# A change to a kernel

A Trainium2 kernel in raw Bass. Each change is traced through the code before it is run; then its result is given, and at the end why.

## The inputs

From the reference program:

~~~python
D_MODEL = 1024
BATCH = 1
SEQ = 1024
DEPTH = 1
GRID_W = 64
N_MIXERS = 3
HEAD_DIM = 64
D_FF = 4 * D_MODEL
D_PLE = 256
NA_HEADS = D_MODEL // HEAD_DIM
NA_KH_MAX = 8
NA_KW = 16
GQA_HEADS = D_MODEL // HEAD_DIM
GQA_KV_HEADS = GQA_HEADS // 4
GQA_GROUP = GQA_HEADS // GQA_KV_HEADS
Q_BLOCK = 128
ROPE_THETA = 10000.0
ML_HEADS = 8
ML_DV = D_MODEL // ML_HEADS
ML_DQK = ML_DV // 2
ML_CHUNK = 64
N_A = (DEPTH + N_MIXERS - 1) // N_MIXERS
N_B = (DEPTH + N_MIXERS - 2) // N_MIXERS
N_C = DEPTH // N_MIXERS
DN_ALPHA = (2 * DEPTH) ** 0.25
DN_BETA = (8 * DEPTH) ** -0.25
EPS = 1e-6
kernel_name = 'hybrid_natten_gqa_mlstm_encoder'
~~~

The reference program's inputs, by name, type and shape:

~~~text
x: float32 [1, 1024, 1024]
p: float32 [1, 1, 1024, 256]
na_w_qkv: float32 [1, 1024, 3072]
na_rpb: float32 [1, 16, 15, 31]
na_w_o: float32 [1, 1024, 1024]
gq_w_qkv: float32 [0, 1024, 1536]
gq_q_norm: float32 [0, 64]
gq_k_norm: float32 [0, 64]
gq_w_o: float32 [0, 1024, 1024]
ml_w_in: float32 [0, 1024, 3104]
ml_b_gates: float32 [0, 32]
ml_norm_g: float32 [0, 1024]
ml_w_o: float32 [0, 1024, 1024]
ln1_g: float32 [1, 1024]
ln1_b: float32 [1, 1024]
w_ff1: float32 [1, 1024, 4096]
w_ff2: float32 [1, 4096, 1024]
ln2_g: float32 [1, 1024]
ln2_b: float32 [1, 1024]
w_ple_gate: float32 [1, 1024, 1024]
w_ple_proj: float32 [1, 256, 1024]
~~~

## The kernel

This version passes the check below. Parts that the changes do not touch are left out, as marked.

~~~python
from contextlib import ExitStack
import numpy as np
import concourse.bass as bass
from concourse import mybir
P = 128
D = 1024
T = 1024
HEAD = 64
HEADS = D // HEAD
PAIRS = HEADS // 2
GRID_W = 64
ROWS = T // GRID_W
KH, KW = 8, 16
GC = 8
GROUPS = T // P
KC = D // P
HALF = 512
# ... lines 18 to 29 left out
K_, Q_ = range(2)
W_COLUMN = {K_: D, Q_: 0}
# ... lines 32 to 36 left out
GROUP_MMS = KC * len(PASSES)
PAIR_GROUPS = 4
FILL = PAIR_GROUPS * GROUP_MMS
STEP_FILL = FILL // UNITS
LAG = 2
# ... lines 42 to 47 stand in the diff
QUARTER = GROUPS // 2
AHEAD_GROUPS = ((K_, 0, 2), (K_, 1, 3), (Q_, 0, 0))
AHEAD_PRODUCTS = GROUP_MMS * len(AHEAD_GROUPS)
KC2 = KC // 2
W_HIGHS, W_LOWS = 2, 4
HIGH_STEP = {K_: (13, 16), Q_: (5 + UNITS, 8 + UNITS)}
LOW_STEP = {K_: (14, 15, 17, 18), Q_: (6 + UNITS, 7 + UNITS, 9 + UNITS, 10 + UNITS)}
# ... lines 55 to 64 left out
LN_LOAD_STEP = (11, 13)
# ... lines 66 to 99 left out
def pieces_at(steps, g):
    return [(kind, jn, i) for jn in range(1, PAIRS) for kind in steps for i, step in enumerate(steps[kind])
# ... lines 102 to 109 left out
def build_program(nc, x, p, w_qkv, rpb, w_o, ln1_g, ln1_b, w_ff1, w_ff2, ln2_g, ln2_b, w_gate, w_proj, mask, out):
    with ExitStack() as ctx:
        S = Shared()
        S.raw_at = aligned(nc.sbuf_base)
        S.raw = ctx.enter_context(nc.sbuf_tensor("weight_raw", [P, 4, D], F32))
        S.ident = ctx.enter_context(nc.sbuf_tensor("identity", [P, P], F32))
        S.act_at = aligned(nc.sbuf_base)
        S.act = [ctx.enter_context(nc.sbuf_tensor(f"act_T_{n}", [P, KC, T], F32R)) for n in ("hi", "lo")]
        S.free_at = aligned(nc.sbuf_base)
        KB = 1024
        S.x1_tile = nc.alloc_sbuf_tensor_at("x1_tile", [P, 2, D], F32, offset=S.free_at + 96 * KB)
        S.gate_w = [[nc.alloc_sbuf_tensor_at(f"gate_w_{n}{i}", [P, D], F32R, offset=S.free_at + place * KB)
                     for i, place in enumerate(places)]
                    for n, places in (("hi", (80, 88, 64, 68)), ("lo", (84, 92, 76, 72)))]
        S.ps = [ctx.enter_context(nc.psum_tensor(f"bank{i}", [P, HALF], F32)) for i in range(8)]
        S.oT = nc.dram_tensor("attention_T", [PAIRS, P, T], F32).ap()
        S.v_parts = nc.dram_tensor("v_parts", [PAIRS, P, GROUPS, 2, 2, HEAD], F32)
        S.rpb_rows = nc.dram_tensor("rpb_rows", [GC, HEADS, DR, 3 * GC], F32).ap()
        S.k_first = nc.dram_tensor("first_k", [2, P, T], F32)
        S.q_first = nc.dram_tensor("first_q", [2, P, HALF], F32)
        S.rpb_stored = ctx.enter_context(nc.semaphore("rpb_rows_stored_and_mask_in"))
        S.raw_in, S.wo_in, S.ff_in = ([ctx.enter_context(nc.semaphore(f"{n}_raw_in{i}")) for i in range(4)]
                                      for n in ("qkv", "w_o", "mlp"))
        S.x1 = nc.dram_tensor("x_after_attention", [GROUPS, P, D], F32).ap()
        S.x1T = nc.dram_tensor("x1_transposed", [2, 2, P, KC // 2, HALF], F32).ap()
        S.gated = nc.dram_tensor("gate", [GROUPS, P, D], F32).ap()
        S.embedded = nc.dram_tensor("ple_embedding", [GROUPS, P, D], F32).ap()
        S.y0 = nc.dram_tensor("residual_and_ple", [GROUPS, P, D], F32).ap()
        S.hid = nc.dram_tensor("hidden_combinations", [len(PRODUCTS), UNITS1, P, HALF], F32).ap()
        S.out_stored = ctx.enter_context(nc.semaphore("out_stored"))
        S.embed_stored = [ctx.enter_context(nc.semaphore(f"embed_stored{i}")) for i in range(3)]
        S.wo_hi, S.wo_lo = (ctx.enter_context(nc.semaphore(f"{m}_then_w_o_{n}_done"))
                            for m, n in (("v_operand_sums", "hi"), ("v_block_summed", "lo")))
        S.x1_stored = [ctx.enter_context(nc.semaphore(f"x1_stored{i}")) for i in range(2)]
        S.x11 = nc.alloc_sbuf_tensor_at("x1_T_B11", [P, KC // 2, HALF], F32, offset=S.free_at + 56 * KB)[:, :, :]
        S.whole = [nc.alloc_sbuf_tensor_at(f"x1_T_whole{q}", [P, KC // 2, P], F32, offset=at)[:, :, :]
                   for q, at in enumerate((S.free_at + 120 * KB, S.free_at + 124 * KB - 128))]
        S.x1T_stored = ctx.enter_context(nc.semaphore("x1_T_stored"))
        S.y_full, S.y_free, S.x1_ready, S.x1_turned, S.x1_copied, S.x1_lo, S.gate_hi, S.gate_lo = (
            ctx.enter_context(nc.semaphore(n)) for n in ("y_full", "y_free", "x1_ready", "x1_turned", "x1_T_copied",
                                                         "x1_T_lo_done", "gate_w_hi_done", "gate_w_lo_done"))
        S.block = ctx.enter_context(nc.Block())
# ... lines 152 to 157 left out
def qkv_chunk(w_qkv, kind, offset):
    return bass.AP(w_qkv.tensor, w_qkv.offset + W_COLUMN[kind] + offset, [[3 * D, P], [P * 3 * D, KC], [1, P]])
# ... lines 160 to 172 left out
def load_rows(sp, S, slot, a, row, rows=1, cols=D, column=0):
# ... lines 174 to 228 left out
def broadcast_row(a):
    return bass.AP(a.tensor, a.offset, [[0, P], [1, D]])
# ... lines 231 to 238 left out
def layer_norm_finish(nc, dve, row, mv, gain, shift, chain, at, deviation, count, ready):
# ... lines 240 to 242 left out
    dve.wait_ge(deviation, count)
    nc.vector.reciprocal(mv[:, 4:5], mv[:, 3:4]).then_inc(chain, 1)
    dve.wait_ge(chain, at + 6)
    for h in range(2):
        cols = slice(h * HALF, (h + 1) * HALF)
        part = row[:, cols].rearrange("p (k t) -> p k t", t=P)
        nc.vector.scalar_tensor_tensor(out=part, in0=part, scalar=mv[:, 4:5], in1=shift[:, h * KC // 2:(h + 1) * KC // 2, :],
                                       op0=ALU.mult, op1=ALU.add).then_inc(ready, 1)
def attention(nc, S, x, w_qkv, rpb, mask, w_o, p, w_proj, ln_g, ln_b, w_gate):
    with ExitStack() as ctx:
        def sb(name, shape, dt=F32):
            return ctx.enter_context(nc.sbuf_tensor(name, shape, dt))
        def sem(name):
            return ctx.enter_context(nc.semaphore(name))
        pair_places = [aligned(nc.sbuf_base)]
        q_at = pair_places[0]
        q_st = sb("q_hi_lo", [P, 2, 2, T], F32R)
        k_st = []
        for n in ("hi", "lo"):
            pair_places.append(aligned(nc.sbuf_base))
            k_st.append(sb(f"k_{n}_twice", [P, 2, 2, T], F32R))
        second_at = [place + 2 * 4 * T for place in pair_places]
        embed_at = aligned(nc.sbuf_base)
        embed_out_tile = sb("embedding_place", [P, T])
        v_at = aligned(nc.sbuf_base)
        v_cat = sb("v_hi_lo", [P, 2, GROUPS, 2, 2, HEAD], F32R)
# ... lines 269 to 280 left out
        prob_at = aligned(nc.sbuf_base)
        prob = sb("probabilities", [P, 4, NB])
        pT = [sb(f"prob_T_{n}", [P, 4, NB], F32R) for n in ("hi", "lo")]
        o_low_at = aligned(nc.sbuf_base)
        o_low = sb("out_low_part", [P, 2, HALF])
        o_st = sb("out_T", [P, T])
# ... lines 287 to 297 left out
        k_doubled = sem("k_doubled")
        v_full = sem("v_full")
        v_hi = sem("v_hi_done")
        v_lo = sem("v_lo_done")
# ... lines 302 to 308 left out
        v_stored = ple_in = [sem(f"v_stored_then_ple_raw_in{i}") for i in range(V_COUNTS)]
# ... lines 310 to 325 left out
        o_lo = sem("attention_lo_done")
        y_full, y_free = S.y_full, S.y_free
        chain = sem("ln1_chain")
        deviation = sem("ln1_deviation")
        x1_ready, x1_stored = S.x1_ready, S.x1_stored
        chunk_in = [sem(f"chunk_in{k}") for k in range(4)]
        x_first_in, w_first_in = S.raw_in[3], S.raw_in[2]
        first_hi, first_lo = sem("first_w_v_hi_done"), sem("first_w_v_lo_done")
        first_step = sem("zeros_and_first_copy_done")
        ident_step = sem("identity_and_bias_place_step")
        x_turned = sem("x_turned")
        x_hi = sem("x_hi_done")
        x_lo = sem("x_lo_done")
        x3_sum = w_sums = recip_done
        block = S.block
        def at(name, shape, offset, dt=F32):
            return nc.alloc_sbuf_tensor_at(name, shape, dt, offset=offset)
        BLOCK = 4 * KC2 * HALF
        def raw_and_low(name, shape, offset):
# ... lines 345 to 351 stand in the diff
        x_sum3 = raw_and_low("x_sum3", [P, KC2, HALF], pair_places[2])
        x_sum42 = raw_and_low("x_sum42", [P, KC2, T], v_at)
        x_sum_hi = [at(f"x_sum_hi{i}", [P, KC2, HALF], pair_places[1] + i * BLOCK, F32R) for i in range(2)]
        w_v_hi = [at(f"w_v_hi{i}", [P, KC2, HALF], place, F32R) for i, place in enumerate((q_at + BLOCK, S.w_at))]
        w11, w12, w_sum3, w_sum1 = (raw_and_low(f"w_v{n}", [P, KC2, HALF], place) for n, place in
                                    (("11", S.raw_at), ("12", S.raw_at + BLOCK), ("_sum3", S.w_at + BLOCK),
                                     ("_sum1", pair_places[2] + BLOCK)))
        w_sum2, w_sum4, w22 = w11, w12, w_sum1
        w11_lo = at("w_v11_low", [P, KC2, HALF], pair_places[1], F32R)
        w_kq = [raw_and_low(f"first_w_{n}", [P, KC, P], place) for n, place in (("k", S.w_at + BLOCK), ("q", prob_at))]
        w_kq_hi = [at(f"first_w_{n}_hi", [P, KC, P], place + BLOCK // 2, F32R)
                   for n, place in (("k", S.w_at + BLOCK), ("q", prob_at))]
        v_first = [at(f"v_product1_{i}", [P, HALF], place)[:, :] for i, place in
                   enumerate([inner_at + 4 * HALF * i for i in range(QUARTER - 1)] + [score_at])]
        v_five = at("v_product5", [P, QUARTER, HALF], prob_at + BLOCK)
        v_one_six = at("v_products1_6", [P, QUARTER, HALF], prob_at)
        x_part = {1: lambda part, k: S.act[part][:, k, 0:HALF], 2: lambda part, k: S.act[part][:, KC2 + k, 0:HALF],
                  3: lambda part, k: S.act[part][:, KC2 + k, HALF:T],
                  5: lambda part, k: (x_sum_hi[0], x_sum1[1])[part][:, k, :],
                  6: lambda part, k: x_sum42[1][:, k, HALF:T] if part else x_sum_hi[1][:, k, :],
                  7: lambda part, k: (x_sum_hi[0], x_sum3[1])[part][:, k, :],
                  4: lambda part, k: x_sum42[1][:, k, 0:HALF] if part else x_sum_hi[1][:, k, :]}
        x_sum_raw = {5: lambda k: x_sum1[0][:, k, :], 6: lambda k: x_sum42[0][:, k, HALF:T],
                     7: lambda k: x_sum3[0][:, k, :], 4: lambda k: x_sum42[0][:, k, 0:HALF]}
        w_raw = {1: w11[0], 2: w12[0], 5: w_sum1[0], 6: w_sum2[0], 7: w_sum3[0], 3: w_sum4[0], 4: w22[0]}
        w5_lo = at("w_v_sum1_low", [P, KC2, HALF], prob_at + BLOCK, F32R)
        w6_lo = at("w_v_sum2_low", [P, KC2, HALF], prob_at, F32R)
# ... lines 379 to 381 left out
        def v_done(p, i):
            return QUARTER * V_PRODUCTS.index(p) + i + 1
# ... lines 384 to 387 left out
        def w_parts(p, k):
            return V_PARTS.index((p, k)) + 1
        def first_w_parts(kind, i):
            return V_PARTS.index((kind - 2, i)) + 1
# ... lines 392 to 405 stand in the diff
        KB = 1024
        wo_places = [pair_places[0], pair_places[1], pair_places[2], v_at, second_at[0], second_at[1]]
        wo_late = [at(f"w_o_{n + 2}", [P, 2, D], place, F32R) for n, place in enumerate(wo_places)]
        o_raw = at("attention_tile", [P, 2, KC, P], second_at[2])
        xin = at("x_tile", [P, 2, D], S.free_at + 112 * KB)
        o_part = [at(f"attention_tile_{n}", [P, 2, KC, P], place, F32R)
                  for n, place in (("hi", S.raw_at), ("lo", S.free_at + 104 * KB))]
        x1 = S.x1_tile
        stats, mv = sb("ln1_stats", [P, 2, 2, 6]), sb("ln1_mean_var", [P, 2, 8])
        act_raw = [at(f"act_places_{i}", [P, KC, T], S.act_at + 32 * KB * i) for i in range(2)]
# ... lines 416 to 419 left out
        gain, shift = (act_raw[i][:, :, T - P:T] for i in range(2))
# ... lines 421 to 433 left out
        def chunk_there(k):
            return chunk_in[k % 4], 16 if k < 2 else 32 if k < 4 else 48 if k < 6 else 64
        W_SUM_1, W_SUM_3, W_22 = (w_added, 16), (w_added, 32), (chunk_in[1], 64)
# ... lines 437 to 441 left out
        def v_source(n):
            i = n % QUARTER
            src = (v_first_bank(i), v_five[:, i, :], v_second_bank(i), v_first_bank(i))[n // QUARTER]
            return src.rearrange("p (e d) -> p e d", d=HEAD)
        def v_there(n):
            i = n % QUARTER
            return ((v_full, v_done(2, i)), (v_sum, QUARTER + i + 1), (v_sum, 2 * QUARTER + i + 1),
                    (v_full, v_done(4, i)))[n // QUARTER]
        def x_highs(k, t):
            return 1 if k == 0 else 2 * k + t
        def x_chunk(k, t):
            first, tiles = (0, GROUPS) if t is None else (t * (GROUPS // 2), GROUPS // 2)
            src = bass.AP(x.tensor, x.offset + first * P * D + k * P, [[D, P], [P * D, tiles], [1, P]])
# ... lines 455 to 461 left out
        def x_raw_dest(k, t):
            place = x_sum42[0][:, k - KC2, :] if k >= KC2 else x_sum3[0][:, k, :]
            return place.rearrange("p (g r c) -> p r g c", r=ROWS, c=GC)[:, t * 8:t * 8 + 8, :, :]
# ... lines 465 to 468 left out
        def w_block(row, c):
            return bass.AP(w_qkv.tensor, w_qkv.offset + V_COLUMN + row * KC2 * P * 3 * D + c * HALF,
                           [[3 * D, P], [P * 3 * D, KC2], [1, HALF]])
        w, w_hi, w_lo = S.w, S.w_hi, S.w_lo
        w_q_first = at("w_q_raw", [P, KC, P], S.w_at + BLOCK + BLOCK // 2)
        def w_source(kind, jn):
            if jn == 0:
                return w_q_first[:, :, :]
            return S.raw[:, kind + 1, :].rearrange("p (k n) -> p k n", k=KC)
        proj_ps, score_ps, tile_ps, out_ps = S.ps[0:2], S.ps[2:4], S.ps[4:6], S.ps[6:8]
        Q_SCALE = HEAD ** -0.5
# ... lines 480 to 487 left out
        def p_turns_at(s):
            return [n for n, at_step in enumerate(P_TURN_STEP) if at_step == s]
        def pT_part(buf, g, first, count):
            slot = (g + first) % 4
            base = buf[:, slot, (1 - first) * P:(2 - first) * P]
            return bass.AP(base.tensor, base.offset, [list(base.ap[0]), [NB - P, count], [1, P]])
        @block.sync
        def _(sp):
            def load_w(kind, offset):
                sp.dma_start(S.raw[:, kind + 1, :].rearrange("p (k n) -> p k n", k=KC),
                             qkv_chunk(w_qkv, kind, offset)).then_inc(S.raw_in[kind], 16)
            def load_bias(h, jn):
                for qr in range(ROWS):
# ... lines 501 to 504 left out
                    src = bass.AP(S.rpb_rows.tensor, start, [[HEADS * DR * 3 * GC, GC], [1, KH * 3 * GC]])
                    sp.dma_start(bias_in[qr * GC:(qr + 1) * GC, h, r0:r0 + KH, :].rearrange("p r w -> p (r w)"), src)\
                      .then_inc(bias_loaded[h], 16)
            def k_twice(par, jn):
                for h in range(2):
                    own, other = slice(HEAD * h, HEAD * (h + 1)), slice(HEAD * (1 - h), HEAD * (2 - h))
                    for part in range(2):
                        if h == 0 and part == 0:
                            sp.wait_ge(proj_free, 2 * PAIR_GROUPS * jn + (4 + 4))
                        sp.dma_start(k_st[part][other, par, h, :].bitcast(F32),
                                     k_st[part][own, par, h, :].bitcast(F32)).then_inc(k_doubled, 16)
            def load_w_v(k):
                return sp.dma_start((w11, w12)[k // KC2][0][:, k % KC2, :],
                                    bass.AP(w_qkv.tensor, w_qkv.offset + V_COLUMN + k * P * 3 * D,
                                            [[3 * D, P], [1, HALF]]))
            def load_w_block(place, row, c):
                return sp.dma_start(place[:, :, :], w_block(row, c))
            def load_first_w(kind, k, count):
                src = bass.AP(w_qkv.tensor, w_qkv.offset + W_COLUMN[kind] + k * P * 3 * D,
                              [[3 * D, P], [P * 3 * D, count], [1, P]])
                return sp.dma_start(w_kq[kind][0][:, k:k + count, :], src)
            def store_v(n):
                c, g = v_tile_of(n)
                row = 2 * 2 * HEAD
                sp.wait_ge(v_lo, n + 1)
# ... lines 530 to 536 stand in the diff
                             bass.AP(S.v_parts, jn * P * row, [[row, P], [1, row]])).then_inc(v_in[par], 16)
            for k in range(KC):
                if k >= 4:
                    sp.wait_ge(*chunk_there(k - 4))
                    sp.wait_ge(x_turned, x_turns(k - 4, 1))
                if k == 1:
                    sp.wait_ge(chunk_in[0], 16)
                if k == 0:
                    sp.dma_start(*x_chunk(k, 0)).then_inc(chunk_in[k], 16)
                    sp.dma_start(*x_chunk(k, 1)).then_inc(x_first_in, 16)
                else:
                    sp.dma_start(*x_chunk(k, None)).then_inc(second_in if k == 1 else chunk_in[k % 4], 16)
                load_w_v(k).then_inc(chunk_in[k % 4] if k else w_first_in, 16)
                if k == 1:
                    load_first_w(K_, 0, KC2).then_inc(S.raw_in[0], 16)
                if k == KC2:
                    load_first_w(K_, KC2, KC2).then_inc(S.raw_in[1], 16)
                if k == KC2 + 1:
                    load_w_block(w_sum1[0], 0, 1).then_inc(s1_sum, 16)
            sp.wait_ge(S.raw_in[1], 16)
            sp.wait_ge(x_turned, x_turns(KC2, 1))
            load_first_w(Q_, 0, KC).then_inc(S.raw_in[1], 16)
            sp.sem_inc(out_stored, 16)
            for c in range(GC):
                src = bass.AP(rpb.tensor, rpb.offset + KW - 1 - GC - c, [[DC, HEADS * DR], [1, 3 * GC]])
                sp.dma_start(S.rpb_rows[c].rearrange("h r w -> (h r) w"), src).then_inc(S.rpb_stored, 16)
            sp.dma_start(col_mask[:, :], mask).then_inc(S.rpb_stored, 16)
            sp.wait_ge(v_full, v_done(2, QUARTER - 1))
            load_w_block(w_sum4[0], 1, 0).then_inc(w_first_in, 16)
            sp.wait_ge(proj_full, 2)
            sp.wait_ge(chunk_in[0], 48)
            load_w_block(w_sum3[0], 0, 0).then_inc(chunk_in[0], 16)
            def store_first(e):
                kind, t, _ = AHEAD_GROUPS[e]
                sp.wait_ge(proj_free, 4 + 2 * (e + 1))
# ... lines 572 to 593 stand in the diff
            for n in range(QUARTER):
                store_v(n)
            sp.wait_ge(first_lo, w_parts(5, KC2 - 1))
# ... lines 597 to 619 stand in the diff
                store_v(n)
            for h in range(2):
                load_bias(h, 1)
            def next_w(kind, jn):
                sp.wait_ge(w_hi, high_count(kind, jn - 1))
# ... lines 625 to 629 left out
            def store_out(j):
                sp.wait_ge(out_done, 4 * j + (4 + 2))
                sp.dma_start(bass.AP(S.oT.tensor, j * P * T, [[T, P], [1, T]]), o_st[:, :]).then_inc(out_stored, 16)
            for j in range(LAST):
# ... lines 634 to 640 left out
                        load_rows(sp, S, k, w_proj, k * P).then_inc(ple_in[k], 16)
                if j:
                    load_bias(1, j + 1)
                    store_out(j - 1)
                sp.wait_ge(pv_done, UNITS * j + 3)
# ... lines 646 to 651 stand in the diff
                if j == LAST - 1:
                    sp.wait_ge(w_lo, low_count(Q_, LAST))
                    load_p(0)
                k_twice(1 - j % 2, j + 1)
# ... lines 656 to 664 left out
            for u in range(2 * GROUPS):
                t, half = divmod(u, 2)
                if u in LN_LOAD_STEP:
                    place, a = ((gain, ln_g), (shift, ln_b))[LN_LOAD_STEP.index(u)]
                    sp.wait_ge(proj_full, PAIR_GROUPS * PAIRS)
                    src = bass.AP(a.tensor, a.offset, [[0, P], [P, KC], [1, P]])
                    sp.dma_start(place, src).then_inc(ln_in, 16)
                if u in EARLY_LOAD_STEP:
                    i = EARLY_LOAD_STEP.index(u)
                    sp.wait_ge(out_stored, 16 * PAIRS)
                    sp.dma_start(early_raw(i)[:, 0:LAST, :], bass.AP(S.oT.tensor, i * P, [[T, P], [P * T, LAST], [1, P]]))\
# ... lines 676 to 688 left out
            for i in range(2):
                sp.dma_start(o_raw[:, i, 0:LAST, :],
                             bass.AP(S.oT.tensor, (2 + i) * P, [[T, P], [P * T, LAST], [1, P]])).then_inc(o_in[i], 16)
# ... lines 692 to 695 left out
            def load_attention(t, par):
                sp.wait_ge(o_lo, t + 1)
                sp.dma_start(o_raw[:, par, :, :], bass.AP(S.oT.tensor, t * P, [[T, P], [P * T, KC], [1, P]]))\
# ... lines 699 to 738 left out
        def _(pool):
# ... lines 740 to 744 left out
            def split(kind, jn, i):
                part = slice(i * KC // W_LOWS, (i + 1) * KC // W_LOWS)
# ... lines 747 to 765 left out
            def difference(out, a, b, count):
                nc.gpsimd.tensor_tensor(out, a, b, ALU.subtract).then_inc(count, 1)
            def add_w_block(place, row, c, nth):
                if nth:
                    pool.wait_ge(w_added, 16 * nth)
                nc.gpsimd.dma_start(place[:, :, :], w_block(row, c), accum_op=ALU.add).then_inc(w_added, 16)
# ... lines 772 to 782 left out
            pool.wait_ge(chunk_in[0], 64)
# ... lines 784 to 794 left out
            def wo_high(n, half):
                cols = slice(half * HALF, (half + 1) * HALF)
# ... lines 797 to 838 left out
        def _(act):
            def split(kind, jn, i):
                part = slice(i * KC // W_HIGHS, (i + 1) * KC // W_HIGHS)
                act.wait_ge(S.raw_in[kind], 16 * jn + 16 + (32 if kind == Q_ else 0))
                if jn:
                    act.wait_ge(proj_full, PAIR_GROUPS * (jn - 1) + 2 * (kind + 1))
                else:
                    act.wait_ge(v_full, v_done(3, QUARTER - 1))
                nc.scalar.activation(w[0][:, kind, part, :], w_source(kind, jn)[:, part, :], ACT.Copy).then_inc(w_hi, 1)
            def evac(jn, gi, h):
                par, kind, t = jn % 2, gi // 2, gi % 2
                dst, rows = (q_st if kind == Q_ else k_st[0]), slice(HEAD * h, HEAD * (h + 1))
                act.wait_ge(proj_full, PAIR_GROUPS * jn + (gi + 1))
                nc.scalar.activation(dst[rows, par, h, t * HALF:(t + 1) * HALF], proj_ps[gi % 2][rows, :],
                                     ACT.Copy, scale=Q_SCALE if kind == Q_ else 1.0).then_inc(proj_hi, 1)
            def w_v_high(p, k):
                if p in (1, 2):
                    chunk = k + KC2 * (p == 2)
                    act.wait_ge(*(chunk_there(chunk) if chunk else (w_first_in, 16)))
                else:
                    act.wait_ge(*{5: W_SUM_1, 6: (w_sum, w_summed(2, k)), 7: W_SUM_3,
                                  3: (w_sum, w_summed(4, k)), 4: W_22}[p])
                if V_PRODUCTS.index(p) >= 2:
                    act.wait_ge(v_full, v_done(V_PRODUCTS[V_PRODUCTS.index(p) - 2], QUARTER - 1))
                nc.scalar.activation(w_high(p)[:, k, :], w_raw[p][:, k, :], ACT.Copy, scale=-1.0 if p == 3 else 1.0)\
                    .then_inc(first_hi, 1)
            def x_sum_high(p, k):
                if p == 5:
                    act.wait_ge(t1_sum, x_turns(k, 1))
                    act.wait_ge(v_full, v_done(1, QUARTER - 1))
                elif p == 6:
                    act.wait_ge(v_operand_sum, operand(6, k))
                elif p == 7:
                    act.wait_ge(x3_sum, 2 * k + 2)
                    act.wait_ge(v_full, v_done(5, QUARTER - 1))
                else:
                    act.wait_ge(v_operand_sum, operand(4, k))
                    act.wait_ge(v_full, v_done(6, QUARTER - 1))
# ... lines 877 to 884 left out
            def first_w_high(kind, i):
                part = slice(i * KC2, (i + 1) * KC2)
                act.wait_ge(*(S.raw_in[1], 32) if kind == Q_ else (S.raw_in[i], 16))
                nc.scalar.activation(w_kq_hi[kind][:, part, :], w_kq[kind][0][:, part, :], ACT.Copy).then_inc(first_hi, 1)
            def first_evac(e):
                kind, _, bank = AHEAD_GROUPS[e]
                act.wait_ge(proj_full, e + 1)
                nc.scalar.activation(kq_place[e][:, 0, :], S.ps[bank][:, :], ACT.Copy,
                                     scale=Q_SCALE if kind == Q_ else 1.0).then_inc(proj_hi, 2)
            def v_copy(p, i):
                if p == 6:
                    act.wait_ge(v_sum, i + 1)
                else:
                    act.wait_ge(v_full, v_done(p, i))
                if p in (5, 6) and i == 2:
                    act.wait_ge(v_full, v_done(p, QUARTER - 1))
                out, bank = {1: (v_first[i], v_first_bank), 5: (v_five[:, i, :], v_second_bank),
                             6: (v_one_six[:, i, :], v_first_bank)}[p]
# ... lines 903 to 909 stand in the diff
                act.wait_ge(x_turned, 2 * k + t + 1)
                nc.scalar.activation(x_dest(0, k, t), x_chunk_T(k, t), ACT.Copy).then_inc(x_hi, 1)
            def turned_tile(j, u):
                g = u % GROUPS
                act.wait_ge(turned, UNITS * j + (u + 1))
                act.wait_ge(pv_done, UNITS * j + (u + 1))
                for first, count in runs_of(g):
                    at = first - blocks_of(g)[0]
                    last = nc.scalar.activation(pT_part(pT[0], g, first, count),
                                                tile_ps[u % 2][:, at * P:(at + count) * P].rearrange(
                                                    "p (b q) -> p b q", b=count), ACT.Copy)
# ... lines 921 to 928 left out
            def out_low(j, h, b):
                act.wait_ge(pv_done, UNITS * j + (GROUPS * h + (5 if b == 0 else 8) + 3))
                act.wait_ge(out_done, 4 * j + (2 * h + b + 1))
                nc.scalar.activation(o_low[0:HEAD, b, :], out_ps[b][HEAD:P, :], ACT.Copy).then_inc(low_done, 1)
            def proj_work(s):
                if s in PROJ_STEP:
                    k = PROJ_STEP.index(s)
                    act.wait_ge(proj_full, PAIR_GROUPS * PAIRS - 1)
                    act.wait_ge(ple_in[k], v_stores(k) + 16)
# ... lines 938 to 963 left out
            w_v_high(1, 0)
            x_raw_copy(0, 1)
            for k in range(1, KC):
                if k == 1:
                    w_v_high(1, 1)
# ... lines 969 to 979 left out
                if k < KC - 1:
                    w_v_high(1 + (k + 1) // KC2, (k + 1) % KC2)
# ... lines 982 to 986 left out
            for i in range(W_HIGHS):
                first_w_high(Q_, i)
            x_sum_high(5, KC2 - 1)
            for k in range(KC2):
                w_v_high(5, k)
# ... lines 992 to 994 left out
            for k in range(KC2):
                w_v_high(6, k)
                x_sum_high(6, k)
                v_high(k)
            for i in range(QUARTER):
                v_copy(5, i)
            for k in range(2):
                w_v_high(7, k)
                x_sum_high(7, k)
            for i in range(2):
                v_copy(6, i)
                w_v_high(7, KC2 // 2 + i)
                x_sum_high(7, KC2 // 2 + i)
            for i in range(2, QUARTER):
                v_copy(6, i)
            for k in range(KC2):
# ... lines 1011 to 1019 stand in the diff
            for n in range(2 * QUARTER + 2, 3 * QUARTER):
                v_high(n)
            for g in range(-UNITS, 0):
                for piece in pieces_at(HIGH_STEP, g):
                    split(*piece)
            for n in range(3 * QUARTER, V_TILES - 1):
# ... lines 1026 to 1031 stand in the diff
                if g == 2 * WEIGH:
                    for i in range(V_COUNTS):
                        act.wait_ge(v_stored[i], v_stores(i))
                for u in embeds_at(last - 1):
                    embedded(u)
# ... lines 1037 to 1073 left out
        def _(dve):
            def evac(jn, gi, h):
                par, kind, cols = jn % 2, gi // 2, slice(gi % 2 * HALF, (gi % 2 + 1) * HALF)
                own, other = slice(HEAD * h, HEAD * (h + 1)), slice(HEAD * (1 - h), HEAD * (2 - h))
                src = proj_ps[gi % 2][own, :]
                dve.wait_ge(proj_hi, 2 * PAIR_GROUPS * jn + (2 * gi + h + 1))
                if kind == Q_:
# ... lines 1081 to 1083 left out
                else:
                    low = nc.vector.tensor_tensor(k_st[1][own, par, h, cols], src, k_st[0][own, par, h, cols].bitcast(F32),
# ... lines 1086 to 1116 left out
            def first_w_low(kind, i):
                part = slice(i * KC2, (i + 1) * KC2)
# ... lines 1119 to 1121 left out
            def first_evac(e):
                kind, _, bank = AHEAD_GROUPS[e]
                hi, low = (kq_place[e][:, part, :] for part in range(2))
                dve.wait_ge(proj_hi, 2 * (e + 1))
                if kind == Q_:
# ... lines 1127 to 1131 left out
            def v_total(p, i):
                dve.wait_ge(v_full, v_done(p, i))
# ... lines 1134 to 1142 left out
            def v_low(n):
                dve.wait_ge(v_hi, n + 1)
                parts = v_place_of(n)
                nc.vector.tensor_tensor(parts[:, :, 1, :], v_source(n), parts[:, :, 0, :].bitcast(F32),
                                        ALU.subtract).then_inc(v_lo, 1)
# ... lines 1148 to 1158 left out
            def turned_tile(j, u):
                dve.wait_ge(turned_hi, UNITS * j + (u + 1))
                g = u % GROUPS
                for first, count in runs_of(g):
                    at = first - blocks_of(g)[0]
                    last = nc.vector.tensor_tensor(
                        pT_part(pT[1], g, first, count),
                        tile_ps[u % 2][:, at * P:(at + count) * P].rearrange("p (b q) -> p b q", b=count),
                        pT_part(pT[0], g, first, count).bitcast(F32), ALU.subtract)
# ... lines 1168 to 1186 left out
            def out_sum(j, h, b):
# ... lines 1188 to 1190 left out
                nc.vector.tensor_tensor(o_st[HEAD * h:HEAD * (h + 1), b * HALF:(b + 1) * HALF],
                                        out_ps[b][0:HEAD, :], o_low[0:HEAD, b, :], ALU.add).then_inc(out_done, 1)
# ... lines 1193 to 1214 left out
            for i in range(W_HIGHS):
                first_w_low(Q_, i)
# ... lines 1217 to 1230 left out
            for k in range(KC2):
                w_v_low(6, k)
                x_sum_low(6, k)
                v_low(k)
# ... lines 1235 to 1241 left out
                w_sum_fourth(k)
            for k in range(KC2):
                w_v_low(3, k)
            for k in range(KC2):
# ... lines 1246 to 1255 stand in the diff
                if n == V_TILES - 2:
                    add_bias(0, 0)
                v_low(n)
                if n == V_TILES - 2:
# ... lines 1260 to 1306 left out
            def tile(t, par, nth):
# ... lines 1308 to 1310 left out
                for h in range(2):
                    cols = slice(h * HALF, (h + 1) * HALF)
# ... lines 1313 to 1326 left out
        def _(pe):
            def project(first, last):
                for m in range(first, last):
# ... lines 1330 to 1334 left out
                    if jn == 0 and i == 0:
                        pe.wait_ge(w_lo, low_count(Q_, 0))
# ... lines 1337 to 1343 left out
            def turn_x(k, t):
                if k == 0 and t:
                    pe.wait_ge(x_first_in, 16)
# ... lines 1347 to 1360 left out
            def idle_products(count):
                for _ in range(count):
                    nc.tensor.matmul(S.ps[7][:, 0:P], score[:, 0, 0:P], score[:, 0, 0:P], start=True, stop=True)
            def v_products(p, i, k, passes=(0, 1, 2)):
# ... lines 1365 to 1370 left out
                if k == KC2 - 1 and (1 in passes if p in (1, 2) else True):
                    mm.then_inc(v_full, 1)
# ... lines 1373 to 1387 left out
            def first_project(e, k):
                kind, t, bank = AHEAD_GROUPS[e]
# ... lines 1390 to 1392 left out
                for n, (wp, ap) in enumerate(PASSES):
# ... lines 1394 to 1398 left out
            def v_product(p):
                for k, i in [(2 * n + m, i) for n in range(KC2 // 2) for i in range(QUARTER) for m in range(2)]:
                    if p == 4 and (k, i) == (KC2 // 2, QUARTER - 1):
                        pe.wait_ge(v_lo, 3 * QUARTER)
# ... lines 1403 to 1407 left out
                    if k == 0:
# ... lines 1409 to 1413 left out
                        elif p == 6:
                            pe.wait_ge(v_lo, i + 1)
# ... lines 1416 to 1420 left out
            def turn_p(j, u):
                pe.wait_ge(prob_ready, UNITS * j + (u + 1))
                pe.wait_ge(turned_lo, UNITS * j + (u + 1))
                if j == 0 and u < 2:
                    pe.wait_ge(v_lo, 3 * QUARTER + u + 1)
                for i in range(len(blocks_of(u % GROUPS))):
                    mm = nc.tensor.transpose(tile_ps[u % 2][:, i * P:(i + 1) * P],
                                             prob[:, u % 4, i * P:(i + 1) * P], S.ident[:, :])
                mm.then_inc(turned, 1)
            def scores(par, j, u):
                h, g = u // GROUPS, u % GROUPS
# ... lines 1432 to 1438 stand in the diff
                for part in range(2):
                    mm = nc.tensor.matmul(score_ps[u % 2][:, 0:P * len(keys)], q_st[:, par, h, g * P:(g + 1) * P],
                                          k_st[part][:, par, h, cols], start=(part == 0), stop=(part == 1))
                mm.then_inc(score_full, 1)
            def weigh_v(par, j, nth, h, k):
                u = GROUPS * h + min(k + 1, GROUPS - 1)
                pe.wait_ge(turned_lo, UNITS * j + (u + 1 + 2))
                if k == 0:
                    if h == 0 and j == 0:
                        pe.wait_ge(v_lo, V_TILES)
# ... lines 1449 to 1467 left out
            def turn_p_rows(n):
                c, th = n % 2, n // 2
                pe.wait_ge(ple_in[2 + th], v_stores(2 + th) + 64)
# ... lines 1471 to 1480 left out
            def embed(u):
# ... lines 1482 to 1491 left out
                for k in range(PC):
                    for n, (wp, ap) in enumerate(PASSES):
# ... lines 1494 to 1497 left out
            def out_products(t, par, k, h, tile):
                for n, (wp, ap) in enumerate(PASSES):
# ... lines 1500 to 1541 left out
            pe.wait_ge(v_lo, 2 * QUARTER + 1)
            project(AHEAD_PRODUCTS, AHEAD)
            pe.wait_ge(v_lo, 3 * QUARTER)
# ... lines 1545 to 1592 left out
PREP = (1, 5, 6, 2, 7, 4, 3)
# ... lines 1594 to 1609 left out
def mlp(nc, S, w_ff1, w_ff2, ln_g, ln_b, w_gate, out):
    with ExitStack() as ctx:
        def at(name, shape, offset, dt=F32):
            return nc.alloc_sbuf_tensor_at(name, shape, dt, offset=offset)
        def sem(name):
            return ctx.enter_context(nc.semaphore(name))
# ... lines 1616 to 1672 left out
        raw_in = [sem(f"w_ff1_in{i}") for i in range(2)]
# ... lines 1674 to 1725 left out
        def w1_part(part, u, p):
            place = (7 * u + PREP.index(p)) % W1_PLACES
# ... lines 1728 to 1802 left out
        def _(sp):
            def load_w1(u):
# ... lines 1805 to 1809 left out
                sp.dma_start(half, bass.AP(w_ff1.tensor, w_ff1.offset + UNIT * u, [[FF, P], [P * FF, KC], [1, UNIT]]))\
                  .then_inc(raw_in[u % 2], 16)
            def load_block(place, half, cols, count):
                src = bass.AP(w_gate.tensor, w_gate.offset + half * KH4 * P * D + cols * HALF, [[D, P], [P * D, KH4], [1, HALF]])
                sp.dma_start(place, src).then_inc(count, 16)
# ... lines 1815 to 1956 left out
        def _(act):
# ... lines 1958 to 1979 left out
            def w1_high(u, i):
                p = PREP[i]
                at = 7 * u + i
                if at >= W1_PLACES:
                    unit, before = divmod(at - W1_PLACES, 7)
                    act.wait_ge(full[PREP[before]], unit + 1)
# ... lines 1986 to 1991 left out
                if p in (1, 2, 4):
                    act.wait_ge(raw_in[u % 2], 16 * (u // 2 + 1))
# ... lines 1994 to 2188 left out
        def _(dve):
# ... lines 2190 to 2216 left out
            def sub(dst, a, b, count):
                nc.vector.tensor_tensor(dst, a, b, ALU.subtract).then_inc(count, 1)
            def sums_1_3(u):
                dve.wait_ge(raw_in[u % 2], 16 * (u // 2 + 1))
# ... lines 2221 to 2376 left out
            def plus(dst, bank, other, count):
                nc.vector.tensor_tensor(dst, bank, other, ALU.add).then_inc(count, 1)
# ... lines 2379 to 2384 left out
            for u in range(UNITS1 + 1):
                mine, before = u < UNITS1, u - 1
                if u:
                    dve.wait_ge(full[3], before + 1)
                    dve.wait_ge(evacuated, evacuations(before + 1, 6))
# ... lines 2390 to 2395 left out
                if u:
                    dve.wait_ge(full[4], before + 1)
                    dve.wait_ge(p1_copied, before + 1)
                    if before:
                        dve.wait_ge(hid_stored[A12], 16 * before)
                        dve.wait_ge(hs_done, in_units(before, HS4))
                    plus(stage[:, A12, :], bank_b(before), first_product[:, before % 2, :], evacuated)
                    dve.wait_ge(square_done, in_units(before + 1, A21))
                    dve.wait_ge(square_done, in_units(before + 1, A22))
                    hidden_sum(before, HS1, A21, A22, ALU.add)
                    dve.wait_ge(square_done, in_units(before + 1, A11))
# ... lines 2407 to 2420 left out
                if u:
                    dve.wait_ge(hs_done, in_units(before + 1, HS1))
                    hidden_sum(before, HS2, HS1, A11, ALU.subtract)
                    dve.wait_ge(square_done, in_units(before + 1, A12))
                    dve.wait_ge(hs_done, in_units(before + 1, HS2))
# ... lines 2426 to 2732 left out
~~~

## The check

Each version is built for the chip and then run in the instruction-level simulator with its race detector on. The run must end, and the outputs must be finite and agree with the reference within bounds. A version can fail by a data race, a semaphore race, a deadlock, NaN or inf, wrong values, a read of memory that it has not written, or a refusal by the build. The simulator fills memory that was never written with NaN and refuses most reads of bytes that still belong to an earlier tile.

## Change 1, to the kernel above

~~~diff
--- before.py
+++ after.py
@@ -42,6 +42,8 @@
 AHEAD = FILL - LAG * STEP_FILL
 V_TILES = 2 * GROUPS
 V_COUNTS = 4
+V_PLACES = (0, 1, 2, 0, 3, 1, 2, 0, 4, 5, 3, 1, 2, 0, 6, 3)
+V_KEPT = {4: 2, 5: 3, 6: 2}
 V_PRODUCTS = (1, 2, 5, 6, 7, 3, 4)
 V_SUMS = (5, 6, 7, 4)
 V_BLOCKS = ((0, 0), (1, 1), (0, 1), (1, 0))
@@ -345,7 +347,8 @@
             return at(name, shape, offset), at(f"{name}_lo", shape, offset, F32R)
         x_places = [at(f"x_chunk{k}", [P, D], prob_at + 4 * D * k)[:, :] for k in range(4)]
         v_place = [at(f"v_tile_parts{i}", [P, HALF // HEAD, 2, HEAD], place, F32R)
-                   for i, place in enumerate((o_low_at, o_low_at + 4 * D, embed_at, S.raw_at))]
+                   for i, place in enumerate((o_low_at, o_low_at + 4 * D, embed_at, S.raw_at, prob_at + BLOCK, prob_at + BLOCK + 4 * D,
+                               S.raw_at + 3 * 4 * D))]
         kq_place = [at(f"first_k_q_parts{e}", [P, 2, HALF], place, F32R)
                     for e, place in enumerate((o_low_at, o_low_at + 4 * D, embed_at))]
         x_sum1 = raw_and_low("x_sum1", [P, KC2, HALF], q_at)
@@ -392,14 +395,21 @@
         def x_sum_parts(p, k):
             return KC2 * V_SUMS.index(p) + k + 1
         def v_place_of(n):
-            return v_place[n if n < 3 else (0, 3, 1, 2)[(n - 3) % 4]]
+            return v_place[V_PLACES[n]]
+        def v_store_count(n):
+            place = V_PLACES[n]
+            if place in V_KEPT:
+                before = [q for q in V_KEPT if q < place and V_KEPT[q] == V_KEPT[place]]
+                return chunk_in[V_KEPT[place]], 64 + 16 * (len(before) + 1)
+            return v_stored[place], 16 * (V_PLACES[:n + 1].count(place) + (place < len(AHEAD_GROUPS)))
         def v_place_free(n):
-            if n < 3:
-                return v_stored[n], 16
-            before = n - 3 if n == 3 else n - 4
-            return v_stored[before % V_COUNTS], v_stores(before % V_COUNTS, before // V_COUNTS + 1)
-        def v_stores(i, count=V_TILES // V_COUNTS):
-            return 16 * (count + (i < len(AHEAD_GROUPS)))
+            place = V_PLACES[n]
+            before = [m for m in range(n) if V_PLACES[m] == place]
+            if before:
+                return v_store_count(before[-1])
+            return (v_stored[place], 16) if place < len(AHEAD_GROUPS) else (v_lo, QUARTER + 2 * (place - 3))
+        def v_stores(i):
+            return v_store_count(max(n for n in range(V_TILES) if V_PLACES[n] == i))[1]
         def v_tile_of(n):
             c, th = V_BLOCKS[n // QUARTER]
             return c, QUARTER * th + n % QUARTER
@@ -530,7 +540,7 @@
                 dst = bass.AP(S.v_parts, (c * (PAIRS // 2) * P * GROUPS + g) * row,
                               [[GROUPS * row, P], [P * GROUPS * row, PAIRS // 2], [1, row]])
                 sp.dma_start(dst, v_place_of(n)[:, :, :, :].bitcast(F32)
-                             .rearrange("p (j h) a d -> p j (h a d)", h=2)).then_inc(v_stored[n % V_COUNTS], 16)
+                             .rearrange("p (j h) a d -> p j (h a d)", h=2)).then_inc(v_store_count(n)[0], 16)
             def load_v(par, jn):
                 row = GROUPS * 2 * 2 * HEAD
                 sp.dma_start(v_cat[:, par, :, :, :, :].bitcast(F32).rearrange("p g h a d -> p (g h a d)"),
@@ -572,22 +582,20 @@
                 place, width = (S.q_first, HALF) if kind == Q_ else (S.k_first, T)
                 sp.dma_start(bass.AP(place, t * HALF, [[width, P], [P * width, 2], [1, HALF]]),
                              kq_place[e][:, :, :].bitcast(F32)).then_inc(v_stored[e], 16)
-            def load_first():
-                sp.wait_ge(v_full, v_done(7, QUARTER - 1))
-                sp.wait_ge(S.raw_in[Q_], 32)
-                sp.dma_start(w_q_first[:, :, :], qkv_chunk(w_qkv, Q_, 0)).then_inc(S.raw_in[Q_], 16)
-                for e in range(len(AHEAD_GROUPS)):
-                    sp.wait_ge(v_stored[e], 16)
-                for part in range(2):
-                    for rows in (slice(0, HEAD), slice(HEAD, P)):
-                        sp.dma_start(k_st[part][rows, 0, :, :].bitcast(F32),
-                                     bass.AP(S.k_first, part * P * T, [[T, HEAD], [HEAD * T, 2], [1, T]]))\
-                          .then_inc(k_doubled, 16)
+            def load_first_q():
+                sp.wait_ge(v_full, v_done(5, QUARTER - 1))
+                sp.wait_ge(v_stored[2], 16)
                 for h in range(2):
                     for part in range(2):
                         rows = slice(HEAD * ((h + part) % 2), HEAD * ((h + part) % 2 + 1))
                         sp.dma_start(q_st[rows, 0, h, 0:HALF].bitcast(F32),
                                      bass.AP(S.q_first, (part * P + h * HEAD) * HALF, [[HALF, HEAD], [1, HALF]]))\
+                          .then_inc(k_doubled, 16)
+            def load_first_k(t):
+                for part in range(2):
+                    for rows in (slice(0, HEAD), slice(HEAD, P)):
+                        sp.dma_start(k_st[part][rows, 0, :, t * HALF:(t + 1) * HALF].bitcast(F32),
+                                     bass.AP(S.k_first, part * P * T + t * HALF, [[T, HEAD], [HEAD * T, 2], [1, HALF]]))\
                           .then_inc(k_doubled, 16)
             for e in range(len(AHEAD_GROUPS)):
                 store_first(e)
@@ -597,23 +605,30 @@
             sp.wait_ge(w_sum, w_summed(2, KC2 - 1))
             sp.wait_ge(chunk_in[1], 48)
             load_w_block(w22[0], 1, 1).then_inc(chunk_in[1], 16)
+            load_first_q()
             sp.wait_ge(ident_step, 3)
             sp.wait_ge(S.rpb_stored, 16 * (GC + 1))
             sp.sem_inc(bias_ready, 2)
             for h in range(2):
                 load_bias(h, 0)
-            load_first()
             sp.wait_ge(w_sum, w_summed(4, KC2 - 1))
             sp.wait_ge(S.raw_in[K_], 16)
             load_w(K_, P)
+            sp.wait_ge(v_full, v_done(7, QUARTER - 1))
+            sp.wait_ge(S.raw_in[Q_], 32)
+            sp.dma_start(w_q_first[:, :, :], qkv_chunk(w_qkv, Q_, 0)).then_inc(S.raw_in[Q_], 16)
+            for i in range(2):
+                sp.wait_ge(v_stored[i], 16)
+            load_first_k(0)
             for n in range(QUARTER, 2 * QUARTER):
                 store_v(n)
+            load_first_k(1)
             sp.wait_ge(v_full, v_done(3, QUARTER - 1))
             load_w(Q_, P)
             for n in range(2 * QUARTER, 3 * QUARTER):
                 store_v(n)
-            for i in range(V_COUNTS):
-                sp.wait_ge(v_stored[i], v_stores(i, 3))
+            for n in list(range(QUARTER)) + list(range(2 * QUARTER, 3 * QUARTER)):
+                sp.wait_ge(*v_store_count(n))
             sp.wait_ge(v_full, v_done(4, QUARTER - 1))
             load_v(0, 0)
             for n in range(3 * QUARTER, V_TILES):
@@ -646,6 +661,8 @@
                 if j + 1 == PAIRS // 2:
                     for i in range(V_COUNTS):
                         sp.wait_ge(v_stored[i], v_stores(i))
+                    for n in (2 * QUARTER + 1, V_TILES - 2):
+                        sp.wait_ge(*v_store_count(n))
                 load_v(1 - j % 2, j + 1)
                 if j + 2 < PAIRS:
                     next_w(Q_, j + 2)
@@ -903,7 +920,7 @@
                 nc.scalar.activation(out, bank(i), ACT.Copy).then_inc(v_copied, 1)
             def v_high(n):
                 act.wait_ge(*v_there(n))
-                if n != QUARTER:
+                if n not in (QUARTER, V_TILES - 2):
                     act.wait_ge(*v_place_free(n))
                 nc.scalar.activation(v_place_of(n)[:, :, 0, :], v_source(n), ACT.Copy).then_inc(v_hi, 1)
             def x_high(k, t):
@@ -1011,9 +1028,13 @@
                 w_v_high(3, k)
             for k in range(KC2):
                 x_sum_high(4, k)
-            for k in range(KC2):
+            for k in range(2):
                 w_v_high(4, k)
-            for n in range(QUARTER, 2 * QUARTER + 2):
+            for n in range(QUARTER, 2 * QUARTER):
+                v_high(n)
+            for k in range(2, KC2):
+                w_v_high(4, k)
+            for n in range(2 * QUARTER, 2 * QUARTER + 2):
                 v_high(n)
             for i in range(W_HIGHS):
                 split(Q_, 0, i)
@@ -1026,6 +1047,8 @@
                 v_high(n)
             softmax_exp(0, 0)
             v_high(V_TILES - 1)
+            for n in (2 * QUARTER, 2 * QUARTER + 1):
+                act.wait_ge(*v_store_count(n))
             for g in range(STEPS):
                 j, s = divmod(g, UNITS)
                 last = g - UNITS * LAST
@@ -1246,10 +1269,10 @@
                 x_sum_low(4, k)
             for i in range(QUARTER):
                 v_total(7, i)
+            for n in range(QUARTER, 2 * QUARTER):
+                v_low(n)
             for k in range(KC2):
                 w_v_low(4, k)
-            for n in range(QUARTER, 2 * QUARTER):
-                v_low(n)
             for i in range(QUARTER):
                 v_total(3, i)
             for n in range(2 * QUARTER, V_TILES):
@@ -1432,7 +1455,9 @@
                 keys = blocks_of(g)
                 cols = slice((g + keys[0]) * P, (g + keys[-1] + 1) * P)
                 if u == 0:
-                    pe.wait_ge(k_doubled, 64 * j + 128)
+                    pe.wait_ge(k_doubled, 64 * j + (192 if j else 128))
+                if j == 0 and u == GROUPS // 2 - 1:
+                    pe.wait_ge(k_doubled, 192)
                 if g % (GROUPS // 2) == 0:
                     pe.wait_ge(proj_free, 2 * PAIR_GROUPS * j + (2 * (2 + g // 4) + h + 1 + 4))
                 pe.wait_ge(score_done, UNITS * j + (u + 1))
~~~

### Trace

1. The hunks, in order.
 - Constants: `V_PLACES` (16 tiles to 7 places), `V_KEPT = {4: 2, 5: 3, 6: 2}`.
 - `v_place` grows to 7: new places at `prob_at + BLOCK`, `prob_at + BLOCK + 4 * D`, `S.raw_at + 3 * 4 * D`.
 - New `v_place_of`, `v_store_count`, `v_place_free`, `v_stores`.
 - `store_v` increments `v_store_count(n)[0]`, which is `v_stored[place]` or `chunk_in[2]`/`chunk_in[3]`.
 - `load_first` is split into `load_first_q`, `load_first_k(0)`, `load_first_k(1)`, and the sync order changes.
 - Added store waits before `load_v(0,0)` and at `j + 1 == PAIRS // 2`.
 - ACT: `v_high` skips the free wait for n in (4, 14); `w_v_high(4, ...)` is split around `v_high(4..7)`; two waits precede the step loop.
 - DVE: `v_low(4..7)` moves ahead of `w_v_low(4, k)`.
 - PE: `scores` waits on `k_doubled` at 128, then 192.

2. Constants: P=128, D=1024, KC=8, KC2=4, GROUPS=8, QUARTER=4, V_TILES=16, BLOCK=4*4*512=8192 bytes. A tile of `v_place` is 8*2*64*4 = 4096 bytes = 4*D.
 Tiles per place: 0: n=0,3,7,13; 1: 1,5,11; 2: 2,6,12; 3: 4,10,15; 4: 8; 5: 9; 6: 14.

3. Store counts. Place 0: 16*(k+1), so n=0→32, 3→48, 7→64, 13→80. Place 1: 32, 48, 64. Place 2: 32, 48, 64. Place 3: 4→16, 10→32, 15→48. Place 4 (n=8): `before` empty, so (chunk_in[2], 80). Place 5: (chunk_in[3], 80). Place 6: `before`=[4], so (chunk_in[2], 96).
 `v_stores(i)` gives 80, 64, 64, 48. The former totals were 80, 80, 80, 64. The users `ple_in[k], v_stores(k) + 16` and `v_stores(2 + th) + 64` follow the function. Each equals the total that its semaphore reaches.

4. Do chunk_in[2] and chunk_in[3] stand at 64 before those stores? The k loop puts on chunk_in[2]: k=2 x and w (32), k=6 x and w (64). On chunk_in[3]: k=3 and k=7, likewise 64. chunk_in[1] differs since k=1's x goes to `second_in`, and it is not used here. `chunk_there(6)` is (chunk_in[2], 64), consistent. Later stores are far from those waits, so 80 and 96 are met uniquely if n=8's store precedes n=14's. Does the n=8 store complete before n=14's is issued? Sync waits `v_store_count(n)` for n=8..11 before the 12..15 stores. Closed.

5. Is the wait at 64 on chunk_in[2] finished before n=8's increment? n=8 needs v_lo 9, which follows products from that data. The pool's own waits at `chunk_in[0], 64` are on index 0. Closed.

6. Same semaphore with two stores in flight: v_stored[0] for n=3 and n=7. n=7's write in `v_high(7)` waits for n=3's store (48), and its store waits `v_lo` 8, so they are ordered. Place 1: n=1 then 5 waits 32. Place 2 likewise. Place 0: n=3 waits n=0's 32; n=0 waits (v_stored[0], 16). Place 3: n=10 waits 16; n=15 waits 32. n=13 waits 64, n=11 waits 48, n=12 waits 48. Closed.

7. Deadlock on place reuse? Sync stores tiles 0..3, then later 4..7 after `load_first_k(0)`. `v_high(4..7)` wait on stores 1, 2, 3 only: n=5 waits 1's store, n=6 2's, n=7 3's; all three are issued in the first loop. Good. n=8 waits (v_lo, QUARTER + 2*(4-3)) = (v_lo, 6); n=9 waits (v_lo, 8). n=10 waits n=4's store, n=11 n=5's, issued in the second loop. n=12 waits n=6's store, n=13 n=7's. n=14 does not wait. n=15 waits n=10's store, in the third loop. No ACT wait depends on a later store.

8. Sync path before the 4..7 stores: `load_first_q` waits v_full v_done(5,3)=12, satisfied by PE. Then ident_step 3, rpb_stored, `w_sum, w_summed(4, KC2-1)`, raw_in[K_], v_done(7,3)=20 and raw_in[Q_] 32. Does v_done(7) depend on DMAs after it? w22 is earlier in the queue, and w_sum3 earlier too. PE's product 7 needs ACT's `w_v_high(7)` and `x_sum_high(7)`, which follow `v_copy(5)`; none waits on sync's later items. `w_sum4` is loaded earlier. Product 3's bank reuse needs v_high of 4..7 perhaps; ACT reaches these after `w_v_high(4, 0..1)`.

9. ACT order: `w_v_high(3, k)`, `x_sum_high(4)`, `w_v_high(4, 0..1)`, then `v_high(4..7)`. `w_v_high(4, k)` waits v_full v_done(V_PRODUCTS[4], 3) = v_done(7,3)=20. `v_there(4..7)` is (v_sum, QUARTER+i+1)=(v_sum, 5..8), the totals for product 7's `v_total(7, i)` on DVE. DVE order: `w_v_low(3)`, `x_sum_low(4)`, `v_total(7)`, `v_low(4..7)`, `w_v_low(4)`. `v_low(4)` waits v_hi 5, which ACT gives after `w_v_high(4, 1)`; that ACT instruction waits W_22 (chunk_in[1], 64), a DMA issued before `load_first_q`. No cycle. `w_v_low(4, k)` presumably waits first_hi; ACT issues k=2,3 after v_high(7), which waits (v_sum, 8) and n=3's store. Closed.

10. `first_hi` order: the added split keeps `w_v_high` calls in order (v_high increments v_hi), so counts hold.

11. Tile 4's place 3, `S.raw_at`, without a wait: w11/w_sum2 occupy raw_at to raw_at+8K. w_sum2's reads include product 6's high (ACT itself) and its low. Where is the low of w_sum2? `w6_lo` is at prob_at, while `w_v_low(6)` on DVE reads w_sum2 raw. ACT is past `w_v_high(4,0)` with v_full 20, and PE's product 6 needed w_v_low(6). Product 6 also read its operands, v_full 16. The earlier version skipped here as well, but the reasoning stands alone. w_sum4 = w12 at raw_at+8192..16384, read for product 3.

12. Place 6 at raw_at+12288..16384: the upper half of w12 (w_sum4 k=2,3), including its `_lo`, the possible low operand of product 3. Tile 14's write has no free wait, but its `v_there(14)` is (v_full, v_done(4,2))=27, after v_done(3)=24. So product 3 has read. But raw slot 3 of `S.raw` may also be used: `w_source` uses slots kind+1, i.e. 1 and 2, so 4..12 KiB. Slot 3 is free of pair loads. Slot 0 is place 3. `load_rows` to slot k with w_proj: ple loads for slot 3 must follow tile 14's store.

13. Who orders that? In the last pair's steps, `load_rows(sp, S, k, w_proj, ...)` lies on sync, its waits partly unseen. Sync at `j + 1 == PAIRS // 2` (j=3) waits `v_store_count(9)` and `(14)` i.e. chunk_in[3] 80 and chunk_in[2] 96. These precede loads for j>3. If the w_proj loads come at the end, ordered. DVE writers over slot 3 follow from there.

14. `load_w(K_, P)` writes slot 1: raw_at+4096..8192, part of w11. Tile 4 uses 0..4096. It is issued after w_summed(4). `load_w(Q_, P)` slot 2 is raw_at+8192..12288, w_sum4's lower half, after v_done(3). Does place 6 (12288+) collide? No.

15. Places 4, 5 at prob_at+8192..16384: holds `v_five` (QUARTER*HALF*4 = 8192 bytes, exactly) and earlier `w5_lo`. `v_five` is read as the source of `v_source(4..7)`. Place 4 = v_five[0..1], place 5 = v_five[2..3]. n=8 waits v_lo 6, i.e. v_low(4), v_low(5) done; n=9 waits v_lo 8. Exact. `kq` raw `first_w_q` at prob_at has 4096 bytes *... [P,8,128] = 4096 bytes; not in this range. Any `v_total` reader of v_five, such as product 3's? `v_total(3)` writes v_second_bank per `v_source` index 2; its inputs are in omitted lines. v_total(3) follows v_low(7) on DVE, and ACT's `v_high(8)` itself waits (v_sum, 9), the completion of v_total(3,0). But v_total(3, 2), (3, 3) might read v_five[2], [3], which is place 5; `v_high(9)` waits v_sum 10 and v_lo 8 only. Strassen structure in this Winograd form: up to signs, blocks are (0,0)=P1+P2; (1,1)=P1+P6+P7+P5; (0,1)=P1+P6+P5+P3; (1,0)=P1+P6+P7+P4. `v_one_six` serves P1 and P6, and P5 must enter too for (0,1).16. That question settles from visible lines. `v_source(4..7)` is `v_five`, so product 7's totals overwrite P5 there; P5 stays in the second bank, which is `v_source(8..11)`. P5 is thus no longer in `v_five` for product 3's totals to want.

17. Places 4 and 5 against probabilities. A transposed run fits one PSUM bank, so NB ≤ 512 and `prob` slot 0 ends by prob_at+2048. `turned_tile` writes pT inside the step loop, after the new waits for (chunk_in[2], 80) and (chunk_in[3], 80).

18. `load_v(0, 0)` needs c=0: V_BLOCKS gives tiles 0..3 and 8..11, exactly those waited. At j=3, c=1 needs 4..7 and 12..15: totals 80, 64, 64, 48 plus chunk_in[2] at 96 for tile 14. Complete.

19. `load_first_q` writes into q par 0, the 8192 bytes at q_at, which are `x_sum1`. Its low is read by product 5, finished at v_full 12; its raw form was overwritten by the low before that. `load_first_k` writes par 0 of k hi (`x_sum_hi[0]`) and lo (`x_sum3`), last used by product 7, v_full 20. q_first is covered by v_stored[2] ≥ 16; k_first by [0] and [1].

20. `k_doubled`: q 64, k(0) 64, k(1) 64, total 192; pair 1 is 256 = 64+192. Keys for g=2 reach column block 3, in half 0; g=3 reaches block 4, and `u == GROUPS // 2 - 1` = 3 waits 192. Values fit.

21. Can wait 128 be met by k(1)'s increments? Sync does not wait on k_doubled between the two loads, and the Trainium skill's DMA page says completion is not FIFO and that two DMAs sharing a semaphore can fill each other's count. For the check, one fact bears on it: the passing kernel loads `w_q_first` (raw_in[Q_] 48), then `load_w(Q_, P)` (64) with no wait on 48 between, while `split(Q_, 0, i)` waits 48. That is the same shape on the same queue, and the detector accepted it. The suspicion stays open as a risk, weakened by that evidence.

22. Weighing: place reuse, counts, block sets and overlays all close. The riskiest new access is `scores(0, u=0)` reading k half 0 under `k_doubled` ≥ 128 with k(1) in flight; the line carrying it is that wait together with the single sync queue. If the check fails, a semaphore race there is the likeliest first finding; the forecast leans to a pass.

Verdict before the run: it passes the check (chance of passing: 64 in 100).

### Result

The version failed with a semaphore race.

~~~text
SemaphoreRace: SP (I-257) increments semaphore 102:qkv_raw_in1 from 48 to 64 and is not ordered after Activation (I-1561)'s wait for it >= 48, which can be met by SP (I-237) (incremented it to 48) and also by this update: on hardware the wait may pass after either.
~~~

## Trying a fix

The message sets SP's I-257, which takes `qkv_raw_in1` from 48 to 64, against Activation's wait for 48. I-237 is the `w_q_first` load (32 to 48), I-257 is `load_w(Q_, P)`, and the wait is in `split(Q_, 0, i)`. SP never waits for 48 between them. Formerly Activation passed `v_high(8)` and `v_high(9)` on stores issued behind `w_q_first`; `v_place_free` now gives `v_lo` 6 and 8, likely what exposed the gap. Step 21 wrongly took this pair as evidence of safety. A repair must order the second increment after the counted ones: SP waits for 48 beside `load_w(Q_, P)`. As a precaution the suspicion of step 21 is treated too: if the increments of `load_first_k(1)` can fill PE's `k_doubled` wait for 128, SP must first wait for 128.

~~~diff
--- before.py
+++ after.py
@@ -623,6 +623,8 @@
             for n in range(QUARTER, 2 * QUARTER):
                 store_v(n)
+            sp.wait_ge(k_doubled, 128)
             load_first_k(1)
             sp.wait_ge(v_full, v_done(3, QUARTER - 1))
+            sp.wait_ge(S.raw_in[Q_], 48)
             load_w(Q_, P)
             for n in range(2 * QUARTER, 3 * QUARTER):
~~~

Both new waits count only DMAs that SP issued earlier: 16 more on `raw_in[Q_]` makes 48, and four query plus four key loads make 128. Neither can deadlock, and each later increment then follows the counted ones. The next pair's copies are issued only after `proj_free` 16, which likely needs PE's projection products behind the 192 wait. The remaining risk is a hidden second fault in the reused places or their stores; a pass is somewhat likelier. Chance of passing: 66 in 100.

The patched version passed the check.

The run confirms that the patched version passes the check (not run on a chip). SP's wait for 48 cures the reported fault. SP now holds back `load_first_k(1)` until 128 and `load_w(Q_, P)` until 48, so those overlaps are given up. No run tested the `k_doubled` hunk alone. "A repair must order the second increment after the counted ones" is too strong: ordering it after ACT's wait also serves. "SP must first wait for 128" is too strong in the same way: ordering `load_first_k(1)` after PE's wait would also close that overlap. That `v_place_free` exposed the gap is a guess.

## Why change 1 failed

For a wait for at least a count, an increment that the wait did not count is safe when it is ordered after the wait, or after the increments that the wait counted. The message gives the first form; the passing run bears out the second.

The Trainium skill's DMA page says that the up to 16 engines of a DMA post separately and that two DMAs in flight on one semaphore can fill each other's count. ACT could read unfinished `w_q_first`, so a chip is exposed too (not run).

Before the change, the stores of tiles 4 and 5, for which `v_high(8)` and `v_high(9)` then waited, were issued behind `w_q_first` on the same queue; ACT's waits for them likely protected the pair.

The trace in hindsight. Step 21 went wrong. It found the exact pair, 48 and 64 on `raw_in[Q_]`, and used it as evidence for safety: "That is the same shape on the same queue, and the detector accepted it." The acceptance was of the kernel before the change, and this diff moves `w_q_first` out of `load_first()` to a later place. The waits between the two loads were never listed for both orders. After the change they are the two on `v_stored`, then `v_lo` 5 to 8 and `v_full` 24. None of these is shown to follow the arrival of 48.

The same step also suspected the `k_doubled` overlap: whether 64 from q plus parts of both K halves could reach 128 at PE's wait. It discounted this by the borrowed acceptance, and step 22 named the single sync queue as support although the DMA page denies completion order. Step 20, "Values fit", checked the totals and the key blocks, not which increments can meet the wait for 128. Step 22 named that overlap as the likeliest first finding, but the race reported was the one on `raw_in[Q_]` that step 21 had set aside. The patched version closes both, so no run shows whether the check would have reported the overlap.

Step 16 states where P5 stays although the lines of `v_total` are left out; that claim is unsupported.

To carry over. When a change moves or splits a DMA that shares a semaphore with a later DMA, or changes the waits that order either DMA or the waiter, list the waits between the two; where a waiter waits for the first count alone, one that proves that count complete, or that its waiter has passed, makes the pair safe, and without one suspect a race. That the old order was accepted does not carry over to the new one.
